# A change to a kernel

A Trainium2 kernel in Tile. Each change is traced through the code before it is run; then its result is given, and at the end why.

## The inputs

From the reference program:

~~~python
D_MODEL = 1024
BATCH = 1
SEQ = 512
DEPTH = 2
CHUNK = 64
N_META = 16
N_HEADS_A = 8
HEAD_DIM = 64
D_A = N_HEADS_A * HEAD_DIM
N_IDX_HEADS = 8
IDX_DIM = HEAD_DIM
TOPK_MAX = 256
POOL_WINDOWS = (2, 4, 8, 16)
N_POOL_GROUPS = len(POOL_WINDOWS)
D_B = D_MODEL // 2
POOL_GROUP_DIM = D_B // N_POOL_GROUPS
Q_BLOCK = 128
ROPE_THETA = 10000.0
EPS = 1e-6
NEG_INF = -1e30
IN_WIDTHS = (D_A, HEAD_DIM, HEAD_DIM, D_A, D_B, D_B, N_IDX_HEADS * IDX_DIM, IDX_DIM, N_IDX_HEADS, 2 * D_MODEL)
D_IN = sum(IN_WIDTHS)
kernel_name = 'hybrid_dsa_pool_gated_block'
_drawn_inputs = setup_inputs
def setup_inputs(seed: int = 0) -> dict:
    key = jax.random.key(seed)
    ks = jax.random.split(key, 12)
    def nrm(k, shape, scale):
        return scale * jax.random.normal(k, shape, jnp.float32)
    return {
        'x': nrm(ks[0], (BATCH, SEQ, D_MODEL), 1.0),
        'meta_tokens': nrm(ks[1], (N_META, D_MODEL), 1.0),
        'norm_gain': 1.0 + nrm(ks[2], (DEPTH, D_MODEL), 0.05),
        'w_in': nrm(ks[3], (DEPTH, D_MODEL, D_IN), D_MODEL ** -0.5),
        'q_norm_gain': 1.0 + nrm(ks[4], (DEPTH, HEAD_DIM), 0.05),
        'k_norm_gain': 1.0 + nrm(ks[5], (DEPTH, HEAD_DIM), 0.05),
        'pool_w': nrm(ks[6], (DEPTH, N_POOL_GROUPS, POOL_GROUP_DIM, POOL_GROUP_DIM), POOL_GROUP_DIM ** -0.5),
        'pool_b': nrm(ks[7], (DEPTH, D_B), 0.02),
        'pool_scale': 1.0 + nrm(ks[8], (DEPTH, D_B), 0.1),
        'w_branch_a': nrm(ks[9], (DEPTH, D_A, D_MODEL), D_A ** -0.5),
        'w_branch_b': nrm(ks[10], (DEPTH, D_B, D_MODEL), D_B ** -0.5),
        'w_out': nrm(ks[11], (DEPTH, D_MODEL, D_MODEL), D_MODEL ** -0.5),
    }
def setup_inputs(seed=0):
    import zlib
    import numpy as np
    out = dict(_drawn_inputs(seed))
    spreads = {}
    factors = {'q_norm_gain': 8.0, 'k_norm_gain': 8.0, 'pool_b': 6.016}
    for name, (base, spread) in spreads.items():
        noise = np.random.default_rng([zlib.crc32(name.encode()), seed]).standard_normal(out[name].shape)
        drawn = base * np.exp(spread * noise) if base else spread * noise
        out[name] = jnp.asarray(drawn.astype(out[name].dtype))
    for name, factor in factors.items():
        out[name] = (out[name] * factor).astype(out[name].dtype)
    return out
~~~

## The kernel

This version passes the check below. Parts that the changes do not touch are left out, as marked.

~~~python
from collections import deque
from contextlib import ExitStack, nullcontext
import concourse.bass as bass
import concourse.tile as tile
from concourse import mybir
from concourse._compat import with_exitstack
F32 = mybir.dt.float32
F32R = mybir.dt.float32r
AF = mybir.ActivationFunctionType
OP = mybir.AluOpType
AX = mybir.AxisListType
D = 1024
KT = D // 128
T = 528
NM = 16
NH = 8
HD = 64
EPS = 1e-6
BIG = 1e30
TAKEN = -3e38
IDX_SCALE = (NH ** -0.5) * (HD ** -0.5)
TOK = [(0, 16), (16, 128), (144, 128), (272, 128), (400, 128)]
HB = 272
NCOL = 968
LB = 6
PB = 4
R_ATT = (1.95, 1.7)
FULL = 1.0
# ... lines 29 to 35 stand in the diff
QN = 2
R_IDX = 3
UF = 2
QI = 3
LEAD = 5
NK = [144, 272, 400, 528]
KPARTS = [[(0, 144)], [(0, 272)], [(0, 400)], [(0, 272), (272, 256)]]
KV = 200
class Metered:
    def __init__(self, engine, cost):
        self.engine, self.cost, self.us = engine, cost, 0.0
    def __getattr__(self, name):
# ... lines 48 to 70 left out
def tile_block(ctx: ExitStack, tc: tile.TileContext, x, meta, w_in, pool_w, w_a, w_b, w_out, rows, hgain, c_tab, out):
    nc = tc.nc
    act, gp = nc.scalar, nc.gpsimd
    pe, dve = Metered(nc.tensor, pe_cost), Metered(nc.vector, dve_cost)
    one = ctx.enter_context(tc.tile_pool(name="one", bufs=1))
    wpool = ctx.enter_context(tc.tile_pool(name="wpool", bufs=2))
    tmp = ctx.enter_context(tc.tile_pool(name="tmp", bufs=2))
# ... lines 78 to 82 left out
    def bank(tag, dt=F32):
        return psum.tile([128, 512], dt, tag=tag, name=tag, bufs=BANKS[tag])
# ... lines 85 to 89 left out
    for l in range(2):
        wi = w_rows(w_in[l], 0, w_in.shape[2])
        keep |= {len(chunks), len(chunks) + 2}
        chunks.append([(wi[:, :, 2176:2432], 0)])
        plain.add(len(chunks))
        chunks.append([(wi[:, :, 512:640], 0), (wi[:, :, 2688:2816], 128)])
        mb = [3784, 4040, 4296, 4552]
        order = [2432, 1664, 1920, 1408, 1152, 0, 640, 896, 256]
        chunks += [[(wi[:, :, c:c + 256], 0)] for c in order]
# ... lines 99 to 104 left out
    W = {"load": 0, "prep": 0, "use": 0}
    raws, ready = {}, {}
    def w_place():
        c = W["load"]
        W["load"] += 1
        kt = chunks[c][0][0].shape[1]
        raws[c] = [wpool.tile([128, kt // 2, 2048 // kt], F32, tag="raw", name="raw", bufs=4) for s in range(2)]
        return c
    def w_fetch(c, s):
        kt = chunks[c][0][0].shape[1]
        for src, o in chunks[c]:
            nc.sync.dma_start(raws[c][s][:, :, o:o + src.shape[2]], src[:, s * kt // 2:(s + 1) * kt // 2, :])
    def w_load():
        if W["load"] < len(chunks):
            c = w_place()
            for s in range(2):
                w_fetch(c, s)
# ... lines 122 to 130 left out
    def w_prep_enqueue(casts_first=False, after=None):
        c = W["prep"]
        if c >= len(chunks):
            return
        W["prep"] += 1
# ... lines 136 to 149 left out
        def high(s):
            his[s] = split(0)
            act.copy(his[s], raws[c][s])
        def low(s):
            dve.tensor_sub(split(1), raws[c][s], f(his[s]))
            if s == 1 and c not in keep:
                del raws[c]
                w_load()
# ... lines 158 to 176 left out
        elif c in by_dma:
            prep_q.extend((lambda: minus(0), lambda: minus(1), lambda: plus(0)))
            if c in metas:
                prep_q.append(lambda: meta_queries(metas[c], raws[c]))
            prep_q.append(lambda: plus(1))
        else:
            prep_q.extend((lambda: high(0), second, lambda: low(1)))
    def mixed_prep(c):
        r0, r1 = raws[c]
        blk = {"a11": r0[:, :, 0:128], "a21": r0[:, :, 128:256], "a12": r1[:, :, 0:128], "a22": r1[:, :, 128:256]}
        src = {"a11": "a11", "a12": "a12", "a22": "a22", "s3": "a11", "s2": "s2", "s1": "a21", "s4": "a12"}
        ops = ready[c]
        def hi(n):
            t = w_tile().rearrange("p (s k e) -> p s k e", s=2, k=4)
            ops[n] = t
            act.copy(t[:, 0], blk[src[n]])
        def lo(n):
            dve.tensor_sub(ops[n][:, 1], blk[src[n]], f(ops[n][:, 0]))
# ... lines 195 to 202 left out
        def i2():
# ... lines 204 to 207 left out
            mix(dve, "a21", "a21", "a22", OP.add)
# ... lines 209 to 223 left out
        def i8():
            lo("a22")
            del raws[c]
            w_load()
# ... lines 228 to 237 left out
    def chunk(ahead=True):
        flush_prep()
        c = W["use"]
        W["use"] += 1
        if ahead:
            w_prep_enqueue()
        return ready.pop(c)
# ... lines 245 to 248 left out
    def later(fn, n=2):
        pend.append((count[0] + n, fn))
# ... lines 251 to 266 left out
    def group_done():
        count[0] += 1
        due = [p for p in pend if p[0] <= count[0]]
        for p in due:
            pend.remove(p)
        for p in due:
            p[1]()
        if prep_q and hold[0]:
            hold[0] -= 1
            prep_one()
        half_done()
        spare[0] += FULL * (pe.us - seen[0]) - (dve.us - seen[1])
        spare[0] = min(spare[0], CAP)
        seen[0], seen[1] = pe.us, dve.us
        while spare[0] > 0 and sel:
            before = dve.us
            try:
                next(sel[0])
            except StopIteration:
                sel.popleft()
            spare[0] -= dve.us - before
        seen[1] = dve.us
    def flush():
        while pend:
            pend.popleft()[1]()
    def drain():
        while fill:
            pump()
    consts = one.tile([128, NCOL], F32, name="consts")
    par = one.tile([32, 128], F32, name="par")
    start = one.tile([128, 2, D], F32, tag="D", name="start")
    junk, mt = start[:, 0, :], start[:16, 1, :]
    dma = nc.sync.dma_start
# ... lines 300 to 308 stand in the diff
                      c_tab[64:, 328:].rearrange("p (s t d) -> p s t d", s=2, t=5)[:, :, 1, :])
# ... lines 310 to 317 stand in the diff
    dve.tensor_copy(idle[:, :256], f(idle[:, :256]))
    def spin(n):
        ps = bank("d")
# ... lines 321 to 339 stand in the diff
    hmask = consts[:, 320:328]
    ctab = consts[:, 328:648].rearrange("p (t d) -> p t d", t=5)
    stab = consts[:, 648:968].rearrange("p (t d) -> p t d", t=5)
# ... lines 343 to 349 stand in the diff
    dram = ctx.enter_context(tc.tile_pool(name="dram", bufs=1, space=bass.MemoryType.DRAM))
    KK = one.tile([128, 2, T], F32R, name="KK")
    KI = {}
    V = one.tile([128, 4, 64], F32, name="V")
    VM = one.tile([16, 64], F32, name="VM")
    wab = one.tile([128, 3, NH], F32, name="wab")
    wsg = one.tile([128, 3, NH], F32, name="wsg")
    Cg = one.tile([128, 5, 64], F32, name="Cg")
    Sg = one.tile([128, 5, 64], F32, name="Sg")
    BV = one.tile([128, 4, 2, 64], F32, name="BV")
    RQ = one.tile([128, 4, NH], F32, name="RQ")
    qm = one.tile([128, NH, 16], F32R, name="qm")
    NR = one.tile([128, 4, NH], F32, name="NR")
    def small(n, name):
        return tmp.tile([128, n], F32, tag=f"sm{n}", name=name, bufs=6)
    def sheet(n, name):
        if n > HB:
            return tmp.tile([128, 544], F32, tag="L", name=name, bufs=LB)
        return tmp.tile([128, HB], F32, tag="tt", name=name, bufs=6)
    def tables(l, keys):
        if keys:
            gk = tmp.tile([128, 64], F32, tag="gk", name="gk", bufs=1)
            gp.tensor_scalar(gk, gains[:, 1, l], -0.125, None, op0=OP.mult)
        g = gk if keys else gains[:, 0, l]
        def bc(g):
            return g[:, None, :].to_broadcast([128, 5, 64])
        def sw(g):
            return g.rearrange("p (a d) -> p a d", a=2)[:, None, ::-1, :].to_broadcast([128, 5, 2, 32])
        s4 = stab.rearrange("p t (a d) -> p t a d", a=2)
        gp.tensor_tensor(Cg, ctab, bc(g), op=OP.mult)
        gp.tensor_tensor(Sg.rearrange("p t (a d) -> p t a d", a=2), s4, sw(g), op=OP.mult)
    def inv_rms(o, i, eng=gp):
        half = mhalf[:o.shape[0], :1].to_broadcast(list(o.shape))
        if i is not None:
            eng.tensor_scalar(o, i, EPS, None, op0=OP.add)
        return gp.tensor_tensor(o, o, half, op=OP.pow).ins
    hhi = one.tile([128, KT, T], F32R, name="hhi")
    hlo = one.tile([128, KT, T], F32R, name="hlo")
    H = hhi, hlo
    NF = [None]
    NM = []
    def norm_cols(l, rstd, tiles):
        a, b = TOK[tiles[0]][0], sum(TOK[tiles[-1]])
        rb = bank("a")
        for t in tiles:
            s, m = TOK[t]
            pe.transpose(rb[:, s - a:s - a + m], rstd[:m, t:t + 1].to_broadcast([m, 128]), ident[:m, :m])
        if a == 0:
            NF[0] = [one.tile([128, 4, T], F32, tag=tag, name="nf") for tag in ("Ahi", "Alo")]
        def column(k):
            dve.scalar_tensor_tensor(NF[0][k // 4][:, k % 4, a:b], RES[0][:, k, a:b],
                                     parT[:, l * 8 + k:l * 8 + k + 1], rb[:, :b - a], op0=OP.mult, op1=OP.mult)
        return column
    def norm_half(l, hf, rstd, lag=1, pool=(1, 3, 5, 7), done=False):
        a, n = (0, HB) if hf == 0 else (HB, T - HB)
        column = (lambda k: None) if done else norm_cols(l, rstd, (0, 1, 2) if hf == 0 else (3, 4))
        nf = [NF[0][k // 4][:, k % 4, a:a + n] for k in range(KT)]
        for k in range(KT + lag):
            if k < KT:
                column(k)
                end = act.copy(hhi[:, k, a:a + n], nf[k])
            if k >= lag:
                j = k - lag
                (gp if j in pool else dve).tensor_sub(hlo[:, j, a:a + n], nf[j], f(hhi[:, j, a:a + n]))
        return end.ins
    def by_columns(ps, n, passes):
        for p, (h, w) in enumerate(passes):
            for k in range(KT):
                j = slice(32 * (k % 4), 32 * (k % 4) + 32)
                pe.matmul(ps[j, :n], h(k), w(k), start=p == 0 and k < 4, stop=p == len(passes) - 1 and k >= 4,
                          skip_group_check=True)
    def meta_sum(ps, n, then):
        part = tmp.tile([128, HB], F32, tag="tt", name="part", bufs=6)
        act.copy(part[:, :n], ps[:, :n])
        def add():
            total = bank("a")
            pe.matmul(total[:16, :n], fold[:, :16], part[:, :n], start=True, stop=True)
            then(total)
        later(add, 1)
    def meta_queries(g, raw):
        ps = bank("d")
        by_columns(ps, 256, [(lambda k: NM[k // 4][:, k % 4, :], lambda k: raw[k // 4][:, k % 4, :])])
        dst = qm[:, 4 * g:4 * g + 4, :]
        later(lambda: meta_sum(ps, 256, lambda total: q_post(0, total, True, dst, g)), 1)
    def tok_group(t, w):
        e = 256
        s, m = TOK[t]
        ps = bank("d")
        for h in H:
            for k in range(KT):
                pe.matmul(ps[:m, :e], h[:, k, s:s + m], w[0][k][:, :e], start=k == 0 and h is hhi, stop=False)
                if h is hlo and k == 3:
                    half_done()
        for k in range(KT):
            pe.matmul(ps[:m, :e], hhi[:, k, s:s + m], w[1][k][:, :e], start=False, stop=k == KT - 1)
        return ps
    def plain_mm(ps, t, k, raw):
        s, m = TOK[t]
        pe.matmul(ps[:m, :KV], NF[0][k // 4][:, k % 4, s:s + m], raw[k // 4][:, k % 4, :KV], start=k == 0,
# ... lines 449 to 456 stand in the diff
        return pss
    def plain_group(t, raw):
        ps = bank("d")
        for k in range(KT):
            plain_mm(ps, t, k, raw)
            if k == 3:
                half_done()
        return ps
    def dense(w, mt_, a, n, rhs=H, kt=KT, late=False):
        ps = bank("d")
        c = slice(mt_ * 128, (mt_ + 1) * 128)
        steps = [(w[0], r, k) for k in range(kt) for r in rhs] + [(w[1], rhs[0], k) for k in range(kt)]
        if late:
            steps.sort(key=lambda e: e[2] == kt - 1 if late == "k" else e[1] is rhs[1])
        parts = max(n * kt // 1024, 1)
        for e, (ww, r, k) in enumerate(steps):
            pe.matmul(ps[:, :n], ww[k][:, c], r[:, k, a:a + n], start=e == 0, stop=e == len(steps) - 1)
            if (e + 1) % (len(steps) // parts) == 0 and e + 1 < len(steps):
                (group_done if (e + 1) * 4 // len(steps) == 2 and parts == 4 else half_done)()
        return ps
    def swapped(ap, h):
        return ap.rearrange("p (h a d) -> p h a d", h=h, a=2)[:, :, ::-1, :]
    def kv_post(l, t, ps):
        s, m = TOK[t]
        p2 = ps[:m, :256].rearrange("p (g c) -> p g c", g=2)[:, :, 0:64]
# ... lines 482 to 490 stand in the diff
        for g, (C, S) in enumerate(((Cg, Sg), (ctab, stab))):
            dve.tensor_tensor(v1[:, g], p2[:, g], C[:m, t], op=OP.mult)
            dve.tensor_tensor(t2[:m, 64 * g:64 * g + 64].rearrange("p (a d) -> p a d", a=2),
# ... lines 494 to 508 stand in the diff
                for h in range(NH):
                    dve.tensor_scalar(BV[:, h // 2, h % 2, :], rp[:, :64], hmask[:, h:h + 1], None, op0=OP.mult)
            later(meta_values, 3)
        gp.tensor_tensor(t1[:m, :128], t1[:m, :128], t2[:m, :128], op=OP.add)
        ks = tmp.tile([128, 4, 128], F32R, tag="P", name="ks", bufs=PB)
# ... lines 514 to 520 stand in the diff
        def trans():
            tp = bank("a", F32R)
            for j in range(4):
                pe.transpose(tp[:, j * 128:j * 128 + m], ks[:m, j, :], identr[:m, :m])
            t4 = f(tp).rearrange("p (g j c) -> p g j c", g=2, j=2)
            act.copy(KK[:, :, s:s + m], t4[:, 0, :, :m])
            act.copy(KI[0][:, :, s:s + m], t4[:, 1, :, :m])
        later(second, 1)
        later(third, 2)
        later(trans, 4)
    def q_post(t, ps, normed, dst, g=0):
        s, m = TOK[t]
        p3 = ps[:m, :256].rearrange("p (h d) -> p h d", h=4)
        t1 = tmp.tile([128, HB], F32, tag="tt", name="t1", bufs=6)
        t2 = tmp.tile([128, HB], F32, tag="tt", name="t2", bufs=6)
        v1 = t1[:m, :256].rearrange("p (h d) -> p h d", h=4)
        C, S = (Cg[:m, t], Sg[:m, t]) if normed else (ctab[:m, t], stab[:m, t])
        dve.tensor_tensor(v1, p3, C[:, None, :].to_broadcast([m, 4, 64]), op=OP.mult)
        dve.tensor_tensor(t2[:m, :256].rearrange("p (h a d) -> p h a d", h=4, a=2), swapped(ps[:m, :256], 4),
                          S.rearrange("p (a d) -> p a d", a=2)[:, None, :, :].to_broadcast([m, 4, 2, 32]), op=OP.mult)
        if normed:
            sq = tmp.tile([128, HB], F32, tag="tt", name="sq", bufs=6)
            act.activation(sq[:m, :256], ps[:m, :256], AF.Square, scale=HD ** -0.5)
            ss = small(4, "ss4")
            rq = small(4, "rq")
        def norms():
            dve.tensor_reduce(ss[:m], sq[:m, :256].rearrange("p (h d) -> p h d", h=4), axis=AX.X, op=OP.add)
            inv_rms(rq[:m] if t == 0 else RQ[:, t - 1, 4 * g:4 * g + 4], ss[:m], dve)
        if normed and t == 0:
            norms()
        gp.tensor_tensor(t1[:m, :256], t1[:m, :256], t2[:m, :256], op=OP.add)
# ... lines 552 to 555 left out
        def second():
            if normed and t == 0:
                dve.tensor_tensor(v1, v1, rq[:m, :, None].to_broadcast([m, 4, 64]), op=OP.mult)
            act.copy(qs[:m, :, 0:64], v1)
            if normed and t:
                norms()
        def third():
            dve.tensor_sub(qs[:m, :, 64:128], v1, f(qs[:m, :, 0:64]))
        def trans():
            tp = bank("a", F32R)
            for h in range(4):
                pe.transpose(tp[:, h * 128:h * 128 + m], qs[:m, h, :], identr[:m, :m])
            act.copy(dst, f(tp).rearrange("p (h c) -> p h c", h=4)[:, :, :m])
        later(second, 1)
        later(third, QN if normed else QI)
        later(trans, QN + 1 if normed else QI + 1)
    SC = {}
    def index_steps(i, g, qS):
        n = NK[i]
        for hh in range(4):
            h = 4 * g + hh
            r = tmp.tile([128, 544], F32, tag="L", name="r", bufs=LB)
            for o, w in KPARTS[i]:
                ps = bank("a")
# ... lines 580 to 582 left out
                act.activation(r[:, o:o + e], ps[:, :e], AF.Relu, scale=wab[:, i - 1, h:h + 1])
            later(lambda h=h, r=r: accumulate(i, h, r), 1)
            yield
    def accumulate(i, h, r):
        n = NK[i]
        if h == 0:
            SC[i] = tmp.tile([128, n], F32, tag=f"sc{i}", name=f"sc{i}", bufs=1)
            dve.tensor_scalar(SC[i], r[:, :n], wsg[:, i - 1, 0:1], 0.0, op0=OP.mult, op1=OP.add)
        else:
            dve.scalar_tensor_tensor(SC[i], r[:, :n], wsg[:, i - 1, h:h + 1], SC[i], op0=OP.mult, op1=OP.add)
        if h == NH - 1:
            dve.memset(SC[i][0:64, n - 64:n], -BIG)
            if i % 2:
                sel.append(topk_steps([i - 1, i]))
    X0 = {name: one.tile([128, n], F32, name=f"late_{name}") for name, n in (("w", NH), ("abs", 4), ("sign", 4))}
    def late_weights():
        wp = bank("a")
        w4 = X0["w"].rearrange("p (g a b) -> p a g b", g=2, a=2)
        for a in range(2):
            pe.matmul(wp[64 * a:64 * a + 64, :4].rearrange("p (g b) -> p g b", g=2), ident[:, 64:128], w4[:, a],
                      start=True, stop=True)
        act.activation(X0["abs"], wp[:, :4], AF.Abs, scale=IDX_SCALE)
        act.activation(X0["sign"], wp[:, :4], AF.Sign, scale=-1.0)
    def late_queries(g, raw, now):
        ps = bank("d")
        for k in range(KT):
            for a in range(2):
                pe.matmul(ps[64 * a:64 * a + 64, :128], NF[0][k // 4][:, k % 4, 80:144],
                          raw[k // 4][:, k % 4, 128 * a:128 * a + 128], start=k == 0, stop=k == KT - 1,
                          skip_group_check=True)
        def post():
            p3 = ps[:, :128].rearrange("p (h d) -> p h d", h=2)
            t1 = tmp.tile([128, HB], F32, tag="tt", name="t1", bufs=6)
            t2 = tmp.tile([128, HB], F32, tag="tt", name="t2", bufs=6)
            v1 = t1[:, :128].rearrange("p (h d) -> p h d", h=2)
            dve.tensor_tensor(v1, p3, ctab0[:, None, :].to_broadcast([128, 2, 64]), op=OP.mult)
            dve.tensor_tensor(t2[:, :128].rearrange("p (h a d) -> p h a d", h=2, a=2), swapped(ps[:, :128], 2),
                              stab0.rearrange("p (a d) -> p a d", a=2)[:, None, :, :].to_broadcast([128, 2, 2, 32]),
                              op=OP.mult)
            gp.tensor_tensor(t1[:, :128], t1[:, :128], t2[:, :128], op=OP.add)
            qs = tmp.tile([128, 2, 128], F32R, tag="P", name="qs", bufs=PB)
            dst = tmp.tile([128, 2, 128], F32R, tag="B", name="q0", bufs=8)
            def trans():
                tp = bank("a", F32R)
                for b in range(2):
                    pe.transpose(tp[:, b * 128:b * 128 + 128], qs[:, b, :], identr)
                act.copy(dst, f(tp)[:, :256].rearrange("p (h c) -> p h c", h=2))
            later(lambda: act.copy(qs[:, :, 0:64], v1), 1)
            later(lambda: dve.tensor_sub(qs[:, :, 64:128], v1, f(qs[:, :, 0:64])), QI)
            later(trans, QI + 1)
            later(lambda: fill.append(late_scores(g, dst)), FI - 1)
        if now:
            post()
        else:
            later(post, 1)
    def late_scores(g, q):
        n = NK[0]
        for b in range(2):
            r = tmp.tile([128, 544], F32, tag="L", name="r", bufs=LB)
            ps = bank("a")
# ... lines 643 to 659 left out
        ps = bank("a")
# ... lines 661 to 684 left out
    def attention(ensure):
# ... lines 686 to 690 left out
                pms[i] = tmp.tile([128, NH, 16], F32, tag="pm", name="pm")
# ... lines 692 to 701 left out
        def soft(u):
# ... lines 703 to 706 left out
            for hh, pi, o, w, ps in st[u]:
# ... lines 708 to 710 left out
                dve.tensor_tensor_reduce(L[hh][:, o:o + e], ps[:, :e], SC[i][:, n - 1::-1] if i == 0 else SC[i][:, o:o + e], 1.0,
                                         3e38 if pi == 0 else mn[:, hh:hh + 1], op0=OP.add, op1=OP.min,
                                         accum_out=mn[:, hh:hh + 1])
            dve.tensor_tensor(mn, mn, RQ[:, i, 2 * j:2 * j + 2], op=OP.mult)
            for hh in range(2):
                h = 2 * j + hh
                act.activation(L[hh][:, :n], L[hh][:, :n], AF.Exp, scale=NR[:, i, h:h + 1], bias=mn[:, hh:hh + 1],
                               accum_out=sm[:, hh:hh + 1])
            st[u] = L, sm
        def scale(u):
# ... lines 721 to 729 left out
        def turn(u):
# ... lines 731 to 733 left out
            for b0 in range(1, i + 2, 2):
                bs = [b for b in (b0, b0 + 1) if b <= i + 1]
                tp = bank("a")
# ... lines 737 to 753 left out
        def meta_turn(i):
            tp = bank("a")
# ... lines 756 to 791 left out
    def meta_attn(qm):
        ps = bank("a")
# ... lines 794 to 806 left out
        tp = bank("a")
# ... lines 808 to 819 left out
    def sums_of_h(l, s0, n2):
        ts_ = one.tile([128, 2, 2, 4, T // 2], F32R, tag="R", name="hsum")
        c0, c1 = slice(s0, s0 + n2), slice(s0 + n2, s0 + 2 * n2)
        far = dram.tile([128, 2, 2, 2, n2], F32, name=f"far{l}")
        nf = NF[0]
        t1_ = []
        def sums(g):
            k = slice(2 * g, 2 * g + 2)
# ... lines 828 to 831 left out
            dma(far[:, 0, g], a0)
            act.copy(ts_[:, 1, 0, k, :n2], a1)
            act.copy(ts_[:, 0, 0, k, :n2], b1)
        def lows(g):
            k = slice(2 * g, 2 * g + 2)
            a1, b0, b1 = nf[0][:, k, c1], nf[1][:, k, c0], nf[1][:, k, c1]
            dve.tensor_tensor(b0, b0, b1, op=OP.subtract)
            dma(far[:, 1, g], b0)
            dve.tensor_sub(ts_[:, 1, 1, k, :n2], a1, f(ts_[:, 1, 0, k, :n2]))
            dve.tensor_sub(ts_[:, 0, 1, k, :n2], b1, f(ts_[:, 0, 0, k, :n2]))
        back = {}
        def fetch(w, g):
            if (w, g) == (0, 1):
                back[w, g] = [(slice(k, k + 1), sheet(n2, "hsheet")[:, None, :n2]) for k in (2, 3)]
            else:
                t = tmp.tile([128, T], F32, tag="B", name="hsheet", bufs=8) if w == 0 else sheet(T, "hsheet")
                back[w, g] = [(slice(2 * g, 2 * g + 2), t[:, :2 * n2].rearrange("p (k c) -> p k c", k=2))]
            for k, t in back[w, g]:
                dma(t, far[:, w, g, k.start - 2 * g:k.stop - 2 * g])
        def high(w, g):
            if w == 0 and not t1_:
                t1_.append(one.tile([128, 2, 4, T // 2], F32R, tag="Alo", name="hsum1"))
            for k, t in back[w, g]:
                act.copy(H[0][:, k, c1] if w else t1_[0][:, 0, k, :n2], t)
# ... lines 856 to 867 left out
        operands = {
# ... lines 869 to 872 left out
            "s2": lambda s, k: ts_[:, 0, s, k, :n2],
            "s3": lambda s, k: ts_[:, 1, s, k, :n2],
# ... lines 875 to 877 left out
    ROLES = [(0, 1, 2), (2, 0, 1), (1, 2, 0)]
    NEEDS = {"a11": 1, "a12": 2, "s2": 4, "s1": 5, "s3": 6, "s4": 7, "a22": 8}
    def mix_gates(zb, ta, s0, n2, operands, splits, alos):
        base = popped[0] - progress[W["use"]]
        for q in range(8):
            c = W["use"]
            W["use"] += 1
            ops = ready[c]
            w_prep_enqueue()
            bs = [bank("d") for _ in range(3)]
            U, S, X = (bs[r] for r in ROLES[q % 3])
# ... lines 889 to 897 left out
            def end():
                done[0] += 1
                group_done()
                while prep_q and (popped[0] < base + 9 * q + LEAD + done[0] * 9 // 7 or (q == 7 and done[0] > 4)):
                    prep_one()
            def gate(eh, t, src, in_sheet):
                j = 2 * q + eh
                cs = slice(s0 + t * n2, s0 + (t + 1) * n2)
                if q < 4:
                    th = src if in_sheet else sheet(n2, "th")[:, :n2]
                    act.activation(th, src, AF.Tanh, scale=0.5)
                    d = zb[:, j, cs]
                    later(lambda: dve.scalar_tensor_tensor(d, th, 1.0, d, op0=OP.add, op1=OP.mult), 2)
                else:
                    act.activation(ta[j - KT][:, cs], src, AF.Tanh, scale=0.5)
            def total(eh, t, ps, part):
                o = sheet(n2, "c")[:, :n2]
                dve.tensor_tensor(o, ps[:, :n2], part, op=OP.add)
                gate(eh, t, o, True)
            def out(ps, name):
                o = sheet(n2, name)[:, :n2]
                act.copy(o, ps[:, :n2])
                return o
            if q >= 4:
                for j in (2 * q - KT, 2 * q + 1 - KT):
                    ta[j] = tmp.tile([128, T], F32, tag="B", name="ta", bufs=8)
# ... lines 924 to 926 left out
            product(X, "a12", True)
# ... lines 928 to 930 left out
            total(0, 0, X, p1)
            end()
            product(S, "s1", True)
            p5 = out(S, "p5")
            end()
            if q == 7:
                alos()
            product(U, "s3", False)
            total(1, 1, U, p5)
            end()
            product(S, "s4", False)
            end()
            product(U, "a22", False)
            total(0, 1, S, u)
            gate(1, 0, U[:, :n2], False)
# ... lines 946 to 1002 stand in the diff
    for l in range(2):
        full = [(0, 0, HB, 0), (1, HB, T - HB, 0)]
        halves = full if l == 0 else [(1, 16, T - 16, 0)]
        KI[0] = one.tile([128, 2, T], F32R, tag="C", name="KI")
        kept = dram.tile([128, KT, T], F32, name="kept0") if l == 0 else rows_kept
        def turn_rows(k):
            t = room[0][:, k % 4]
            dve.transpose(t, RES[0][:, k, 16:])
            rows_ = rows_kept.rearrange("(b i) f -> i b f", i=32)
            def leave():
                for a in range(4):
                    dma(rows_[:, :, k * 128 + 32 * a:k * 128 + 32 * a + 32],
                        t[32 * a:32 * a + 32].rearrange("p (b j) -> p b j", j=32))
            later(leave, 1)
        rate[0] = R_IDX
        def index_queries(t, g, w):
            qi = tmp.tile([128, 4, 128], F32R, tag="B", name="qi", bufs=8)
            ps = tok_group(t, w)
# ... lines 1021 to 1034 stand in the diff
        group_done()
        turns = deque(range(4, KT))
# ... lines 1037 to 1046 stand in the diff
            else:
                index_queries(t, 0, w)
            if l and t > 2:
                turn_rows(turns.popleft())
            group_done()
            if (what, t) == ("k", 4):
                del raws[kv]
                w_load()
                w_prep_enqueue(True, halved)
        w = chunk()
        for t in range(1, 5):
            if t == 1:
                late_chunk(1, early_raw + 2)
            else:
                index_queries(t, 1, w)
            for k in (2 * t - 2, 2 * t - 1) if l == 0 else ():
                dma(kept[:, k, :], RES[0][:, k, :])
            group_done()
        s0, n2 = (0, T // 2) if l == 0 else (16, (T - 16) // 2)
        early, late, last_sum, operands = sums_of_h(l, s0, n2)
        def queries(g):
            w = chunk()
            for t in range(1, 5):
                dst = QS[t - 1, g] = tmp.tile([128, 4, 128], F32R, tag="B", name="qq", bufs=8)
                ps = tok_group(t, w)
                later(lambda t=t, ps=ps, dst=dst: q_post(t, ps, True, dst, g), 1)
                group_done()
        tables(l, False)
        sb = one.tile([128, 4, T], F32, tag="D", name="silb")
        for c in range(2):
            w = chunk()
            for mi in range(2):
                j = 2 * c + mi
                for hf, a, n, o in halves:
                    ps = dense(w, mi, a, n)
                    th = sheet(n, "th")
                    act.activation(th[:, :n], ps[:, :n], AF.Tanh, scale=0.5)
                    later(lambda th=th, ps=ps, j=j, a=a, n=n: dve.scalar_tensor_tensor(
                        sb[:, j, a:a + n], th[:, :n], 1.0, ps[:, :n], op0=OP.add, op1=OP.mult), 1)
                    group_done()
                    if hf and early:
# ... lines 1088 to 1090 left out
        mhi = one.tile([128, 4, T], F32R, tag="Ahi", name="mhi")
        mlo = one.tile([128, 4, T], F32R, tag="Alo", name="mlo")
        def finish(j, u, cur):
            dve.scalar_tensor_tensor(cur[:, 16:544], cur[:, 16:544], 1.0 / (2 << j), u[:, 16:544], op0=OP.mult,
                                     op1=OP.subtract)
        def mix(j, u, pj, l=l, pw=pw, sb=sb, mhi=mhi, mlo=mlo, halves=halves):
            b = parT[:, 16 + 4 * l + j:17 + 4 * l + j]
            s = psc[:, 4 * l + j:4 * l + j + 1]
            pss = []
            for hf, a, n, o in halves:
                ps = bank("a")
                pe.matmul(ps[:, :n], pw[:, j, :], pj[:, 16 + a:16 + a + n], start=True, stop=True)
                pss.append(ps)
            def second():
                for (hf, a, n, o), ps in zip(halves, pss):
                    d = sb[:, j, a:a + n]
                    dve.scalar_tensor_tensor(d, ps[:, :n], b, d, op0=OP.add, op1=OP.mult)
                    act.activation(mhi[:, j, a:a + n], d, AF.Copy, scale=s)
            def third():
                for hf, a, n, o in halves:
                    dve.scalar_tensor_tensor(mlo[:, j, a:a + n], sb[:, j, a:a + n], s, f(mhi[:, j, a:a + n]),
                                             op0=OP.mult, op1=OP.subtract)
            later(second, 1)
            later(third, 2)
        drain()
        for c in (1, 0):
            w = chunk()
            for mi in (1, 0):
                j = 2 * c + mi
                u = tmp.tile([128, 544], F32, tag="L", name="u", bufs=LB)
                gp.memset(u[:, 0:16], 0.0)
                for hf, a, n, o in full:
                    ps = dense(w, mi, a, n)
                    act.copy(u[:, 16 + a:16 + a + n], ps[:, :n])
                    group_done()
                cur, other = u, None
                for e in range(j + 1):
# ... lines 1128 to 1130 left out
                    gp.tensor_tensor(nxt[:, lo_:544], cur[:, lo_:544], cur[:, lo_ - d:544 - d], op=OP.add)
                    other = cur if cur is not u else None
                    cur = nxt
                gp.tensor_tensor(cur[:, 16:32], cur[:, 16:32], rect[:, j, :], op=OP.mult)
                later(lambda j=j, u=u, cur=cur: finish(j, u, cur), UF + j // 2)
                later(lambda j=j, u=u, cur=cur: mix(j, u, cur), UF + 1 + j // 2)
        zb = one.tile([128, KT, T], F32, tag="C", name="zb")
        ta = {}
        queries(0)
        sa = one.tile([128, 4, T], F32, tag="D", name="sila")
        SIL["a"] = sa
        for c in range(2):
            w = chunk()
            for mi in range(2):
                j = 2 * c + mi
                for hf, a, n, o in halves:
                    ps = dense(w, mi, a, n)
                    th = sheet(n, "th")
                    act.activation(th[:, :n], ps[:, :n], AF.Tanh, scale=0.5)
                    later(lambda th=th, ps=ps, j=j, a=a, n=n: dve.scalar_tensor_tensor(
                        sa[:, j, a:a + n], th[:, :n], 1.0, ps[:, :n], op0=OP.add, op1=OP.mult), 1)
                    group_done()
# ... lines 1153 to 1163 left out
        fill.append(attend())
# ... lines 1165 to 1168 left out
        for c in range(2):
            w = chunk()
# ... lines 1171 to 1199 left out
        for c in range(2):
            w = chunk()
            for mi in range(4):
# ... lines 1203 to 1215 left out
                if c == 0:
                    if mi == 0:
                        RES[0] = one.tile([128, KT, T] if l == 0 else [128, 4, D], F32, tag="R", name="res")
# ... lines 1219 to 1223 left out
        if l == 0:
# ... lines 1225 to 1256 left out
            room[0] = one.tile([128, 4, 512], F32, tag="D", name="turned")
# ... lines 1258 to 1274 left out
            hooks = {0: lambda: stats(1), 1: lambda: norm_half(1, 1, mm, KT)}
# ... lines 1276 to 1293 left out
_OUT = (1, 512, 1024)
# ... lines 1295 to 1317 left out
def kernel(**inputs):
# ... lines 1319 to 1324 left out
    rows = [np.asarray(inputs[n]).reshape(-1, 128) for n in ('norm_gain', 'pool_b', 'pool_scale')]
    heads = [np.asarray(inputs[n]).reshape(-1) for n in ('q_norm_gain', 'k_norm_gain')]
    given += [("rows", np.concatenate(rows)), ("head_gains", np.concatenate(heads)), ("tables", _tables())]
    for name, a in given:
        arrays[f"in_{name}_dram"] = a
        args.append(nc.dram_tensor(f"in_{name}_dram", a.shape, mybir.dt.from_np(a.dtype), kind="ExternalInput").ap())
    args.append(nc.dram_tensor("out_0_dram", _OUT, F32, kind="ExternalOutput").ap())
# ... lines 1332 to 1335 left out
~~~

## The check

Each version is built for the chip and then run in the instruction-level simulator with its race detector on. The run must end, and the outputs must be finite and agree with the reference within bounds. A version can fail by a data race, a semaphore race, a deadlock, NaN or inf, wrong values, a read of memory that it has not written, or a refusal by the build. The simulator fills memory that was never written with NaN and refuses most reads of bytes that still belong to an earlier tile. Tile gives a tile its slot at its first write; tiles of one tag take their slots in the order in which the code first writes them, while other ready work may be reordered; a deadlock over slots is found when the kernel is built.

## Change 1, to the kernel above

~~~diff
--- before.py
+++ after.py
@@ -29,7 +29,6 @@
 CAP = 1.5
 W0 = 16
 W1 = 4
-W2 = 3
 LAG0 = 2
 LAG2 = 3
 FI = 6
@@ -300,9 +299,8 @@
     xt = one.tile([128, 4, D], F32, tag="C", name="xt")
     dma(consts[:, :128], c_tab[:, :128])
     dma(xt[:, 0, :], x[0, 0:128, :])
-    dma(xt[:, 1, :], x[0, 128:256, :])
+    act.dma_start(par, rows)
     act.dma_start(mt, meta)
-    act.dma_start(par, rows)
     late_tab = one.tile([128, 2, 64], F32, name="late_tab")
     for a in range(2):
         act.dma_start(late_tab[64 * a:64 * a + 64],
@@ -310,8 +308,6 @@
     warm = one.tile([128, 1], F32, name="warm")
     ones = one.tile([128, 1], F32, name="ones")
     dve.memset(ones, 1.0)
-    mhalf = one.tile([128, 1], F32, name="mhalf")
-    dve.memset(mhalf, -0.5)
     act.activation(warm, ones, AF.Exp)
     idle = tmp.tile([128, 544], F32R, tag="L", name="idle", bufs=LB)
     dve.memset(f(idle[:, :256]), 0.0)
@@ -321,19 +317,16 @@
         for _ in range(n):
             pe.matmul(ps[:, :256], idle[:, :128], idle[:, :256], start=True, stop=True)
     spin(W0)
-    roused = one.tile([128, 1], F32, name="roused")
-    gp.tensor_scalar(roused, ones, EPS, None, op0=OP.add)
-    gp.tensor_tensor(roused, roused, mhalf, op=OP.pow)
     gains = one.tile([128, 2, 2, 64], F32, name="gains")
     first, kv = w_place(), w_place()
-    w_fetch(kv, 0)
-    w_fetch(kv, 1)
+    for s in range(2):
+        w_fetch(kv, s)
+    for t in range(1, 4):
+        dma(xt[:, t, :], x[0, t * 128:(t + 1) * 128, :])
     dma(consts[:, 128:], c_tab[:, 128:])
     dma(gains, bass.AP(tensor=hgain.tensor, offset=hgain.offset, ap=[[0, 128], [128, 2], [64, 2], [1, 64]]))
     for s in range(2):
         w_fetch(first, s)
-    for t in range(2, 4):
-        dma(xt[:, t, :], x[0, t * 128:(t + 1) * 128, :])
     ident = consts[:, 0:128]
     rect = consts[:, 128:192].rearrange("p (g c) -> p g c", g=4)
     repl = consts[:16, 192:320]
@@ -343,7 +336,12 @@
     ctab0, stab0 = late_tab[:, 0], late_tab[:, 1]
     identr = one.tile([128, 128], F32R, name="identr")
     act.copy(identr, ident)
+    mhalf = one.tile([128, 1], F32, name="mhalf")
+    dve.memset(mhalf, -0.5)
     parT = one.tile([128, 32], F32, name="parT")
+    rowed = one.tile([128, 6, 5], F32, name="rowed")
+    RR = rowed[:, 0:2, :].rearrange("p a t -> p t a")
+    ss0, e0, hr, ir = (rowed[:, i] for i in range(2, 6))
     fold = one.tile([128, 32], F32, name="fold")
     psc = one.tile([128, 8], F32, name="psc")
     RES = [one.tile([128, KT, T], F32, tag="R", name="res")]
@@ -449,8 +447,8 @@
                   stop=k == KT - 1)
     def plain_trio(raw, mid):
         pss = [bank("v"), bank("d"), bank("d")]
-        for t in (1, 2):
-            for k in range(KT):
+        for k in range(KT):
+            for t in (1, 2):
                 plain_mm(pss[t], t, k, raw)
         mid()
         by_columns(pss[0], KV, [(lambda k: NF[0][k // 4][:, k % 4, 0:32], lambda k: raw[k // 4][:, k % 4, :KV])])
@@ -482,9 +480,14 @@
         sq = tmp.tile([128, 64], F32, tag="tt", name="sq", bufs=6)
         ss = small(1, "ss")
         act.activation(sq[:m], ps[:m, 0:64], AF.Square, scale=HD ** -0.5, accum_out=ss[:m])
-        rk = small(1, "rk")
-        with tc.issue_after(first_root[0]) if l == 0 else nullcontext():
+        if l == 0:
+            act.activation(ss[:m], ss[:m], AF.Relu, bias=e0[:m, t:t + 1])
+            gp.tensor_tensor(RR[:m, t, 0:1], ss[:m], mhalf[:m], op=OP.pow)
+            half, raised, plain_ = hr[:m, t:t + 1], ir[:m, t:t + 1], RR[:m, t, 1:2]
+        else:
+            rk = small(1, "rk")
             inv_rms(rk[:m], ss[:m])
+            half, raised, plain_ = 0.5, IDX_SCALE, 1.0
         t1 = tmp.tile([128, HB], F32, tag="tt", name="t1", bufs=6)
         t2 = tmp.tile([128, HB], F32, tag="tt", name="t2", bufs=6)
         v1 = t1[:m, :128].rearrange("p (g d) -> p g d", g=2)
@@ -494,15 +497,15 @@
                               p2[:, g].rearrange("p (a d) -> p a d", a=2)[:, ::-1, :],
                               S[:m, t].rearrange("p (a d) -> p a d", a=2), op=OP.mult)
         if t:
-            act.activation(V[:, t - 1, :], ps[:, 64:128], AF.Copy, scale=0.5)
+            act.activation(V[:, t - 1, :], ps[:, 64:128], AF.Copy, scale=half)
             if t == 1:
-                act.copy(X0["w"], ps[:, 192:200])
-                later(late_weights, 3)
+                act.activation(X0["w"], ps[:, 192:200], AF.Copy, scale=plain_)
+                later(late_weights, 1)
             else:
-                act.activation(wab[:, t - 2], ps[:, 192:200], AF.Abs, scale=IDX_SCALE)
+                act.activation(wab[:, t - 2], ps[:, 192:200], AF.Abs, scale=raised)
                 act.activation(wsg[:, t - 2], ps[:, 192:200], AF.Sign)
         else:
-            act.activation(VM, ps[:m, 64:128], AF.Copy, scale=0.5)
+            act.activation(VM, ps[:m, 64:128], AF.Copy, scale=half)
             def meta_values():
                 rp = bank("a")
                 pe.matmul(rp[:, :64], repl, VM, start=True, stop=True)
@@ -514,7 +517,10 @@
         k4 = ks[:m].rearrange("p (g a) (b d) -> p g a b d", g=2, b=2)
         b1 = v1[:, :, None, :].to_broadcast([m, 2, 2, 64])
         def second():
-            dve.tensor_scalar(t1[:m, :64], t1[:m, :64], rk[:m], None, op0=OP.mult)
+            if l == 0:
+                dve.tensor_tensor(v1, v1, RR[:m, t, :, None].to_broadcast([m, 2, 64]), op=OP.mult)
+            else:
+                dve.tensor_scalar(t1[:m, :64], t1[:m, :64], rk[:m], None, op0=OP.mult)
             act.copy(k4[:, :, 0], b1)
         def third():
             dve.tensor_sub(k4[:, :, 1], b1, f(k4[:, :, 0]))
@@ -946,57 +952,80 @@
             end()
             splits()
             ready.pop(c)
-    ss0 = one.tile([128, 5], F32, name="ss0")
-    rstd = one.tile([128, 5], F32, name="rstd0")
     dve.memset(ss0, 1.0)
-    first_root = [None]
-    def x_half(hf, after=None):
-        a, n = (0, HB) if hf == 0 else (HB, T - HB)
-        ts_ = (0, 1, 2) if hf == 0 else (3, 4)
-        raised = None
-        for t in ts_:
-            s, m = TOK[t]
-            src = mt if t == 0 else xt[:, t - 1, :]
-            if t == 2:
-                dve.tensor_tensor_reduce(RES[0].rearrange("p k t -> p (k t)")[:, :D], src, src, 1.0 / D, 0.0,
-                                         op0=OP.mult, op1=OP.add, accum_out=ss0[:m, t:t + 1])
-            else:
-                with tc.issue_after(after) if after else nullcontext():
-                    squared = act.activation(junk[:m], src, AF.Square, scale=D ** -0.5, accum_out=ss0[:m, t:t + 1]).ins
-        for c in (slice(0, 2), slice(2, 3)) if hf == 0 else (slice(3, 5),):
-            with tc.issue_after(raised) if raised else nullcontext():
-                raised = inv_rms(rstd[:, c], ss0[:, c])
-        first_root[0] = raised
-        for t in (1, 0, 2) if hf == 0 else ts_:
-            s, m = TOK[t]
-            src = mt if t == 0 else xt[:, t - 1, :]
-            kk = KT if t == 0 else 4
-            for k0 in range(0, KT, kk):
-                tp = bank("v" if t == 0 else "a")
-                for k in range(kk):
-                    c = (k0 + k) * 128
-                    pe.transpose(tp[:, k * m:(k + 1) * m], src[:, c:c + 128], ident[:m, :m])
-                with tc.issue_after(squared):
-                    (act.copy if (t, k0) in ((1, 4), (2, 0), (2, 4), (3, 4), (4, 4)) else dve.tensor_copy)(
-                        RES[0][:, k0:k0 + kk, s:s + m], tp[:, :kk * m].rearrange("p (k c) -> p k c", k=kk))
-    x_half(0)
-    tp = bank("d")
-    pe.transpose(tp[:, :32], par, ident[:32, :32])
-    dve.tensor_copy(parT, tp[:, :32])
-    spin(W1)
-    first_tile = norm_cols(0, rstd, (0, 1))
-    spin(W2)
-    second_tile = norm_cols(0, rstd, (2,))
-    for column in (first_tile, second_tile):
+    def x_rows(t):
+        return mt if t == 0 else xt[:, t - 1, :]
+    def x_turn(t):
+        s, m = TOK[t]
+        kk = KT if t == 0 else 4
+        for k0 in range(0, KT, kk):
+            tp = bank("v" if t == 0 else "a")
+            for k in range(kk):
+                c = (k0 + k) * 128
+                pe.transpose(tp[:, k * m:(k + 1) * m], x_rows(t)[:, c:c + 128], ident[:m, :m])
+            (act.copy if k0 else dve.tensor_copy)(
+                RES[0][:, k0:k0 + kk, s:s + m], tp[:, :kk * m].rearrange("p (k c) -> p k c", k=kk))
+    def x_roots(tiles):
+        for t in tiles:
+            m = TOK[t][1]
+            act.activation(junk[:m], x_rows(t), AF.Square, scale=D ** -0.5, accum_out=ss0[:m, t:t + 1])
+        c = slice(tiles[0], tiles[-1] + 1)
+        inv_rms(RR[:, c, 1], ss0[:, c])
+        gp.tensor_scalar(e0[:, c], ss0[:, c], EPS, EPS * EPS, op0=OP.mult, op1=OP.add)
+    def row_scales(tiles):
+        c = slice(tiles[0], tiles[-1] + 1)
+        dve.tensor_scalar(hr[:, c], RR[:, c, 1], 0.5, None, op0=OP.mult)
+        dve.tensor_scalar(ir[:, c], RR[:, c, 1], IDX_SCALE, None, op0=OP.mult)
+    def gained(s):
+        w = raws[kv][s][:, :, :KV]
+        dve.tensor_tensor(w, w, parT[:, 4 * s:4 * s + 4, None].to_broadcast([128, 4, KV]), op=OP.mult)
+    def x_mm(ps, t, ks):
+        s, m = TOK[t]
+        for k in ks:
+            pe.matmul(ps[:m, :KV], RES[0][:, k, s:s + m], raws[kv][k // 4][:, k % 4, :KV], start=k == 0,
+                      stop=k == KT - 1)
+    def first_keys():
+        tp = bank("d")
+        pe.transpose(tp[:, :32], par, ident[:32, :32])
+        dve.tensor_copy(parT, tp[:, :32])
+        x_roots((0, 1))
+        x_turn(1)
+        gained(0)
+        x_turn(0)
+        spin(W1)
+        pss = [None, bank("d"), bank("d")]
+        x_mm(pss[1], 1, range(4))
+        gained(1)
+        column = norm_cols(0, RR[:, :, 1], (0, 1))
         for k in range(KT):
             column(k)
-    halved = norm_half(0, 0, rstd, KT, (), True)
-    for b in range(2):
-        NM.append(tmp.tile([128, 4, 32], F32, tag="pm", name="nm"))
-        act.copy(NM[b], NF[0][b][:, :, 0:32])
-    dve.tensor_scalar(psc, parT[:, 24:32], 0.5, None, op0=OP.mult)
-    dve.tensor_reduce(fold, ident.rearrange("p (j c) -> p c j", j=4), axis=AX.X, op=OP.add)
-    tables(0, True)
+        x_mm(pss[1], 1, range(4, KT))
+        x_roots((2,))
+        x_turn(2)
+        dve.tensor_scalar(psc, parT[:, 24:32], 0.5, None, op0=OP.mult)
+        dve.tensor_reduce(fold, ident.rearrange("p (j c) -> p c j", j=4), axis=AX.X, op=OP.add)
+        pss[0] = bank("v")
+        by_columns(pss[0], KV, [(lambda k: RES[0][:, k, 0:32], lambda k: raws[kv][k // 4][:, k % 4, :KV])])
+        column = norm_cols(0, RR[:, :, 1], (2,))
+        for k in range(4):
+            column(k)
+        x_turn(3)
+        for k in range(4, KT):
+            column(k)
+        x_roots((3, 4))
+        tables(0, True)
+        x_mm(pss[2], 2, range(KT))
+        row_scales((0, 1, 2))
+        halved = norm_half(0, 0, None, KT, (1, 3, 5, 7), True)
+        for b in range(2):
+            NM.append(tmp.tile([128, 4, 32], F32, tag="pm", name="nm"))
+            act.copy(NM[b], NF[0][b][:, :, 0:32])
+        x_turn(4)
+        return pss, halved
+    def x_group(t):
+        ps = bank("d")
+        x_mm(ps, t, range(KT))
+        later(lambda: kv_post(0, t, ps), 1)
     hooks = {0: lambda: None}
     rows_kept = dram.tile([T - 16, D], F32, name="kept1")
     room = [None]
@@ -1021,14 +1050,13 @@
             later(lambda: q_post(t, ps, False, qi), 1)
             later(lambda: fill.append(index_steps(t - 1, g, qi)), FI)
         kv = W["use"] + 1
-        pss = plain_trio(raws[kv], hooks[0])
+        early_raw = W["use"]
         if l == 0:
-            w_prep_enqueue(True)
-        early_raw = W["use"]
-        w = chunk()
-        W["use"] += 1
-        if l == 0:
-            x_half(1, halved)
+            pss, halved = first_keys()
+        else:
+            pss = plain_trio(raws[kv], hooks[0])
+            w = chunk()
+            W["use"] += 1
         for t in (1, 2):
             later(lambda t=t, ps=pss[t]: kv_post(l, t, ps), 1)
         later(lambda ps=pss[0]: meta_sum(ps, KV, lambda total: kv_post(l, 0, total)), 1)
@@ -1037,10 +1065,33 @@
         def late_chunk(g, c, now=False):
             late_queries(g, raws.pop(c), now)
             w_load()
-        late_chunk(0, early_raw, True)
-        halved = norm_half(0, 1, rstd, KT) if l == 0 else hooks[1]()
-        group_done()
-        for what, t in (("q", 2), ("k", 3), ("k", 4), ("q", 3), ("q", 4)):
+        if l == 0:
+            x_group(3)
+            group_done()
+            w_prep_enqueue(True)
+            w = chunk()
+            W["use"] += 1
+            column = norm_cols(0, RR[:, :, 1], (3, 4))
+            row_scales((3, 4))
+            x_group(4)
+            group_done()
+            for k in range(KT):
+                column(k)
+            late_chunk(0, early_raw, True)
+            del raws[kv]
+            w_load()
+            halved = norm_half(0, 1, None, KT, (1, 3, 5, 7), True)
+            group_done()
+            index_queries(2, 0, w)
+            group_done()
+            w_prep_enqueue(True, halved)
+            order = ("q", 3), ("q", 4)
+        else:
+            late_chunk(0, early_raw, True)
+            halved = hooks[1]()
+            group_done()
+            order = ("q", 2), ("k", 3), ("k", 4), ("q", 3), ("q", 4)
+        for what, t in order:
             if what == "k":
                 ps = plain_group(t, raws[kv])
                 later(lambda t=t, ps=ps: kv_post(l, t, ps), 1)
~~~

### Trace

1. The diff, hunk by hunk:
   - `W2` goes.
   - Input DMAs: `par` before `mt` on the ACT queue; all `xt` tiles 1..3 after the kv weight fetch on SP (tag "C").
   - `mhalf` moves down; the `roused` warm-up goes.
   - New tile `rowed` [128, 6, 5]: rows 0..1 are `RR`, rows 2..5 are `ss0, e0, hr, ir`.
   - `plain_trio`: the k and t loops swap (banks "d").
   - `kv_post`: at l == 0 a root from `e0`, scales `half, raised, plain_` from `hr, ir, RR`; `late_weights` after 1 group.
   - `second`: at l == 0 it multiplies `v1` by both columns of `RR`.
   - `x_half` is replaced by `x_rows, x_turn, x_roots, row_scales, gained, x_mm, first_keys, x_group` (banks "a", "v", "d"; tiles `RES[0]`, `raws[kv]`).
   - The layer loop branches on l for keys 3 and 4 and the order of queries.

2. Moved DMAs and `mhalf`. Who writes what before the first read? `dma(xt[:, 0, :], ...)` stays, and `for t in range(1, 4)` writes 1, 2, 3; `x_rows(4)` is `xt[:, 3, :]`, so all four are covered. `mt` and `par` are each still written once. `mhalf` is memset before `inv_rms` is first called inside `first_keys`. `roused` was only a warm-up whose value nothing printed reads. All names needed are written first.

3. The algebra. With r = (ss0+EPS)^-0.5 and raw keys k~, the normalised key's scale is r·(r²·m + EPS)^-0.5 = (m + EPS·(ss0+EPS))^-0.5. `gp.tensor_scalar(e0[:, c], ss0[:, c], EPS, EPS * EPS, op0=OP.mult, op1=OP.add)` gives exactly EPS·ss0 + EPS². `Relu` of a positive sum plus bias leaves it unchanged, and pow -0.5 goes to `RR[:m, t, 0:1]`. Index keys, values and index weights take r itself: `RR[..., 1]`, `hr = 0.5 r`, `ir = IDX_SCALE r`. The sign needs no positive factor. The mathematics agrees with the old path.

4. `gained`. Are the weights scaled once and on every used column? `KV` is 200: key 0..63, value 64..127, index key 128..191, index weights 192..199. `gained(0)` scales `raws[kv][0]` with `parT[:, 0:4]`, `gained(1)` scales half 1 with `parT[:, 4:8]`; `x_mm` with k = 0..3 reads half 0, and `range(4, KT)` reads half 1 after `gained(1)`. `by_columns` comes after both. `kv` is 1 from `w_place`, and `W["use"] + 1` is also 1 at l = 0.

5. PSUM in `first_keys`. Could banks run out? "d": the `par` transpose, the spin bank, `pss[1]`, `pss[2]`; the first two have their last use early, so two stay live. `mix_gates` holds three "d" at once, so `BANKS["d"]` supports x_group's third. "a": `norm_cols` for tile 2 holds one while `x_turn(3)` takes two in turn, each released by its copy; the old code held two `norm_cols` banks together, so at least two exist. Columns 4..7 on DVE do not depend on x_turn(3)'s second half, whose copy is `act.copy` as `k0` is 4. "v": `x_turn(0)` is copied out before `by_columns`. No cycle appears.

6. Slots. `KI` (tag "C") is first written by a `trans` deferred 4 groups from `kv_post`; the last reader of `xt`, `x_turn(4)`, is written before any `kv_post`. `hsum` (tag "R") comes after `x_group(4)`, the last key matmul on `RES[0]`. `NF[0]` is created when `a == 0`, by `norm_cols(0, RR[:, :, 1], (0, 1))`, before any column. These hold.

7. Operands. `scale=half` is a [128, 1] SBUF AP on ScalarE, a per-partition pointer scale, which the Trainium skill's ScalarE page allows. GpSimd's new ops touch `rowed`, `ss` and `mhalf`, all SBUF, so the rule that it cannot reach PSUM is kept. `rowed` adds 120 bytes per partition, while `ss0`, `rstd` and `roused` are removed.

8. The new column reads of `rowed`, tile by tile. Who writes column t before `kv_post(0, t, ...)`? 
   - `ss0`: memset whole, then accumulators. 
   - `e0` and `RR[:, :, 1]`: `x_roots((0, 1))`, `((2,))`, `((3, 4))`, all in `first_keys`; columns 0..4 are covered. 
   - `hr` and `ir`: `row_scales((0, 1, 2))` in `first_keys`, columns 0..2; `row_scales((3, 4))` is in the layer loop, columns 3..4. 
   So columns 3 and 4 of `hr, ir` depend on where that second call stands.

9. Run the queue by hand at l = 0. After `first_keys`, `kv_post` for 1 and 2 and `meta_sum` are queued with count+1; the next printed `group_done()`, before `turns = deque(...)`, runs them. They read columns 1 and 2 of `hr`/`ir`, which are written; the deferred meta tile reads column 0, also written. Let count now be c.
   - `x_group(3)`: the matmuls, then `later(lambda: kv_post(0, t, ps), 1)`, so `pend` holds (c+1, kv_post 3).
   - `group_done()`: `count[0] += 1` gives c+1; `due` is every entry with `p[0] <= count[0]`; kv_post(0, 3) is called there and then.
   - Only afterwards come `w_prep_enqueue(True)`, `w = chunk()`, `column = norm_cols(...)` and `row_scales((3, 4))`.

10. Does kv_post(0, 3) really read the column at once? Its body sets `half, raised, plain_ = hr[:m, t:t + 1], ir[:m, t:t + 1], RR[:m, t, 1:2]` and, without deferral, issues `act.activation(V[:, t - 1, :], ps[:, 64:128], AF.Copy, scale=half)` and `act.activation(wab[:, t - 2], ps[:, 192:200], AF.Abs, scale=raised)` with t = 3. These read `hr[:, 3]` and `ir[:, 3]`, whose only writers are emitted later in the code. Can scheduling save it? Tile tracks dependencies in traced order, so the read has no writer before it, and the later `row_scales` is ordered behind the read as a write after read. Nothing else writes rows 4 and 5 of `rowed`: `dve.memset(ss0, 1.0)` covers row 2 only. The bytes are in a tile of a `bufs=1` pool with its own default tag, never held by another tile.

11. For tile 4 the order is right: `row_scales((3, 4))` precedes `x_group(4)` and its `group_done`. Only tile 3 is early.

12. The rest of the loop. `late_chunk(0, early_raw, True)` reads `NF[0]` columns 80:144, written by the first columns. `del raws[kv]` follows `x_group(4)`. `index_queries(2, 0, w)` reads tokens 144..271 of `hhi, hlo`, filled by `norm_half(0, 0, ...)`. In `plain_trio` the two interleaved accumulation groups sit in different banks, so neither `start` clears the other's bits. No second fault.

13. Weighing: one certain fault. `hr[:, 3]` and `ir[:, 3]` are read before any write on every schedule. With NaN-filled memory the values of tokens 272..399 and their index weights would also turn NaN, but the cause met first is the read of never-written bytes. The forecast is a failure as such a read, with NaN the nearest alternative name.

Verdict before the run: it reads memory that it has not written, or goes out of bounds (chance of passing: 3 in 100).

### Result

The version read memory that it had not written, or went out of bounds.

~~~text
RuntimeError: Attempt to read data for sbuf tensor rowed_125 (id: 22) accessed memory that's uninitialized
~~~

## Trying a fix

Steps 9 and 10 found this fault: rowed_125 is the tile `rowed`, whose rows `hr` and `ir` lack column 3 when kv_post(0, 3) reads them. `row_scales((3, 4))` must precede the `group_done()` after `x_group(3)`; its inputs already exist from `first_keys`.

~~~diff
--- before.py
+++ after.py
@@ -1067,4 +1067,5 @@
             w_load()
         if l == 0:
+            row_scales((3, 4))
             x_group(3)
             group_done()
@@ -1073,5 +1074,4 @@
             W["use"] += 1
             column = norm_cols(0, RR[:, :, 1], (3, 4))
-            row_scales((3, 4))
             x_group(4)
             group_done()
~~~

Columns 3 and 4 of `hr` and `ir` are now written before either key tile reads them, from `RR` columns that `x_roots((3, 4))` filled. Columns 0 to 2 were already in order. The move adds no tile, bank or slot. What remains is a fault hidden so far: the tag "P" slots, left-out preparation code, or rounding that changes the chosen indices. A pass is likely. Chance of passing: 82 in 100.

The patched version passed the check.

The run confirms that the moved call closes the unwritten read and that no second fault the check can see lay behind it; the patched version was not run on a chip. The patch cures the fault. It gives up only the call's place behind `x_group(3)`, `chunk()` and `norm_cols`, and keeps the rest of the change. The end of `first_keys`, after `x_roots((3, 4))`, is another place by the code.

## Why change 1 failed

The rule comes from the code and the message: a read traced with no earlier writer has nothing to wait for, and a writer traced later is ordered behind it as a write after read, so no schedule can supply one. Before the change `kv_post` needed no such writer: `inv_rms` filled `rk` inside it, and the other scales were constants. By the code a chip would be harmed: ScalarE would scale tile 3's values and index weights by leftover bytes.

The trace in hindsight. One list is short. Step 7 gives `rowed`, `ss` and `mhalf` as all that GpSimd's new ops touch, but `norm_half(0, 0, ...)` now passes `(1, 3, 5, 7)` where it passed `()`, so GpSimd also does subtractions on `hlo`, `NF[0]` and `hhi`. Those are SBUF tiles, so its conclusion stands.

Steps 8 to 10 decided the case, and they hold, save that step 9 counts two reads too many: `kv_post(0, 1)` and the meta tile's `kv_post(0, 0)` slice columns 1 and 0 of `ir` as `raised` but do not use them, which changes nothing. The recounts agree: 6·5·4 = 120 bytes, tokens 272 to 399, key columns up to 199. Step 11 is right that tile 4 was safe. The first result settles whether NaN or the unwritten read would be met first.

Step 5 rests partly on bank counts whose lines are left out, using printed uses as lower bounds. The pass of the patched version bears out its conclusion, and that of step 6 on slots, for that version.

To carry over. When a change makes a deferred callback read values that other code computes, compare its delay with the next counter step and check that the writer of each part it reads is emitted before that read, especially when the parts are filled in separate calls.
